# A change to a kernel

A Trainium2 kernel in raw Bass. Each change is traced through the code before it is run; then its result is given, and at the end why.

## The inputs

From the reference program:

~~~python
D_MODEL = 1024
BATCH = 1
SEQ = 256
DEPTH = 1
CHUNK = 64
D_CONV = 3 * D_MODEL // 4
CONV_WIDTH = 31
D_SSM = D_MODEL // 4
SSM_GROUP = 16
N_SSM_GROUPS = D_SSM // SSM_GROUP
SSM_STATE = 64
D_IN = 2 * D_CONV + D_SSM + 2 * D_MODEL
N_EXPERTS = 32
TOP_K = 4
D_FF_EXPERT = D_MODEL
SWIGLU_LIMIT = 7.0
SWIGLU_ALPHA = 1.702
MOE_BLOCK = 256
NORM_EPS = 1e-6
kernel_name = "hybrid_conformer_s5_moe_block"
_drawn_inputs = setup_inputs
def setup_inputs(seed: int = 0) -> dict:
    key = jax.random.key(seed)
    ks = jax.random.split(key, 32)
    f32 = jnp.float32
    L, D, G, P, H = DEPTH, D_MODEL, N_SSM_GROUPS, SSM_STATE, SSM_GROUP
    E, F = N_EXPERTS, D_FF_EXPERT
    def nrm(k, shape, scale):
        return jax.random.normal(k, shape, f32) * scale
    log_step = jax.random.uniform(ks[9], (L, G), f32, math.log(1e-3), math.log(1e-1))
    a_re = -0.5 + nrm(ks[7], (L, G, P), 0.01)
    a_im = math.pi * jnp.arange(P, dtype=f32)[None, None, :] + nrm(ks[8], (L, G, P), 0.01)
    return {
        "x": nrm(ks[0], (BATCH, SEQ, D), 1.0),
        "norm_mix_g": 1.0 + nrm(ks[1], (L, D), 0.05),
        "w_in": nrm(ks[2], (L, D, D_IN), D ** -0.5),
        "conv_w": nrm(ks[3], (L, CONV_WIDTH, D_CONV), CONV_WIDTH ** -0.5),
        "conv_b": nrm(ks[4], (L, D_CONV), 0.02),
        "conv_ln_g": 1.0 + nrm(ks[5], (L, D_CONV), 0.05),
        "conv_ln_b": nrm(ks[6], (L, D_CONV), 0.02),
        "w_conv_out": nrm(ks[10], (L, D_CONV, D), D_CONV ** -0.5),
        "ssm_a_re": a_re,
        "ssm_a_im": a_im,
        "ssm_log_step": log_step,
        "ssm_b_re": nrm(ks[11], (L, G, P, H), (2 * H) ** -0.5),
        "ssm_b_im": nrm(ks[12], (L, G, P, H), (2 * H) ** -0.5),
        "ssm_c_re": nrm(ks[13], (L, G, H, P), (2 * P) ** -0.5),
        "ssm_c_im": nrm(ks[14], (L, G, H, P), (2 * P) ** -0.5),
        "ssm_d": nrm(ks[15], (L, D_SSM), 1.0),
        "w_ssm_glu": nrm(ks[16], (L, D_SSM, D_SSM), D_SSM ** -0.5),
        "b_ssm_glu": nrm(ks[17], (L, D_SSM), 0.02),
        "w_ssm_out": nrm(ks[18], (L, D_SSM, D), D_SSM ** -0.5),
        "w_out": nrm(ks[19], (L, D, D), D ** -0.5),
        "norm_ffn_g": 1.0 + nrm(ks[20], (L, D), 0.05),
        "w_router": nrm(ks[21], (L, D, E), D ** -0.5),
        "b_router": nrm(ks[22], (L, E), 0.01),
        "w_gate_up": nrm(ks[23], (L, E, D, 2 * F), D ** -0.5),
        "b_gate_up": nrm(ks[24], (L, E, 2 * F), 0.02),
        "w_down": nrm(ks[25], (L, E, F, D), F ** -0.5),
        "b_down": nrm(ks[26], (L, E, D), 0.02),
        "norm_final_g": 1.0 + nrm(ks[27], (D,), 0.05),
    }
def setup_inputs(seed=0):
    import zlib
    import numpy as np
    out = dict(_drawn_inputs(seed))
    spreads = {}
    factors = {'conv_ln_b': 2.916,
     'ssm_a_re': 64.0,
     'b_ssm_glu': 7.726,
     'b_gate_up': 5.38,
     'b_down': 6.171,
     'ssm_a_im': 2.75,
     'ssm_b_re': 4.07,
     'ssm_b_im': 5.884,
     'ssm_c_re': 3.614,
     'ssm_c_im': 3.244}
    for name, (base, spread) in spreads.items():
        noise = np.random.default_rng([zlib.crc32(name.encode()), seed]).standard_normal(out[name].shape)
        drawn = base * np.exp(spread * noise) if base else spread * noise
        out[name] = __import__('jax').numpy.asarray(drawn.astype(out[name].dtype))
    for name, factor in factors.items():
        out[name] = (out[name] * factor).astype(out[name].dtype)
    return out
~~~

## The kernel

This version passes the check below. Parts that the changes do not touch are left out, as marked.

~~~python
import itertools
import numpy as np
import concourse.bass as bass
from concourse import mybir
from contextlib import ExitStack
F32 = mybir.dt.float32
BF16 = mybir.dt.bfloat16
I32 = mybir.dt.int32
U32 = mybir.dt.uint32
ALU = mybir.AluOpType
ACT = mybir.ActivationFunctionType
AX = mybir.AxisListType
D = 1024
T = 256
TT = T // 128
KD = D // 128
DC = 768
KC = DC // 128
W = 31
DS = 256
G, P, H = 16, 64, 16
ST = G * P // 128
E = 32
TOPK = 4
FF = 1024
CAP = 64
MORE = T // CAP - 1
EPS = 1e-6
CH = 2048
SLOTS = 24
PER = 12
# ... lines 32 to 36 left out
C2 = float(np.float32(np.round((TWO_PI - C1) * 2 ** 20) / 2 ** 20))
C3 = float(TWO_PI - C1 - C2)
ROUND = 12582912.0
SCAN_TAPS = 8
# ... lines 41 to 47 stand in the diff
AGAIN_STEPS = 6
MORE_STEPS = MORE * BLOCK_STEPS + AGAIN_STEPS
def build(nc, x, norm_mix_g, w_in, conv_w, conv_b, conv_ln_g, conv_ln_b, w_conv_out,
          ssm_a_re, ssm_a_im, ssm_log_step, ssm_b_re, ssm_b_im, ssm_c_re, ssm_c_im, ssm_d,
          w_ssm_glu, b_ssm_glu, w_ssm_out, w_out, norm_ffn_g, w_router, b_router,
          w_gate_up, b_gate_up, w_down, b_down, norm_final_g, out):
    with ExitStack() as ctx:
        def sb(name, shape, dt=F32):
            return ctx.enter_context(nc.sbuf_tensor(name, shape, dt))
        def sem(name):
            return ctx.enter_context(nc.semaphore(name))
        ring = sb("ring", [128, SLOTS * CH])
        def at(slot, n, off=0):
            return ring[:, slot * CH + off:slot * CH + off + n]
        def grid(ap, *dims):
            names = "abcd"[:len(dims)]
            sizes = {c: d for c, d in zip(names[1:], dims[1:])}
            return ap.rearrange(f"p ({' '.join(names)}) -> p {' '.join(names)}", **sizes)
# ... lines 66 to 81 left out
        PADT = T + W - 1
# ... lines 83 to 102 left out
        area = sb("area", [128, 3584])
        hT = grid(area[:, 0:2048], KD, T)
        uT = grid(area[:, 2048:2560], 2, T)
        q_pool = grid(area[:, 2560:3072], 2, T)
        diag = grid(area[:, 2688:2944], TT, 128)
        rstd_all = area[:, 3072:3328]
        sig_a = grid(area[:, 3072:3584], 2, T)
        mean, rstdc = area[:, 3072:3328], area[:, 3328:3584]
# ... lines 111 to 118 stand in the diff
        gate = sb("gate", [128, TT, E + 1])
        pick = sb("pick", [128, TT, CAP])
# ... lines 121 to 128 stand in the diff
        numf = spread[0:1, :, :, :].rearrange("p t d s -> p (t d s)")[:, 0:3 * E + 1]
        late = spread[:, :, :, :].rearrange("p t d s -> p (t d s)")
        par = late[:, 0:54]
        taps = grid(late[:, 54:54 + KC * W], KC, W)
# ... lines 133 to 146 left out
        bank = [ctx.enter_context(nc.psum_tensor(f"bank{i}", [128, 512], F32)) for i in range(8)]
# ... lines 148 to 154 left out
        ss, rstd, ss4 = sm[:, 0:2], sm[:, 2:4], sm[:, 4:8]
        top_sum, neg_top = sm[:, 8:10], sm[:, 10:12]
# ... lines 157 to 166 left out
        wconv_in = sem("wconv_in")
        wssm_in = sem("wssm_in")
        wout_in = sem("wout_in")
        ffn_in = sem("ffn_in")
# ... lines 171 to 177 stand in the diff
        consts = sem("consts")
        params_pe = sem("params_pe")
        params_sb = sem("params_sb")
        x_sq = sem("x_sq")
# ... lines 182 to 243 left out
        gmT_sb = sem("gmT_sb")
        nums_ready = sem("nums_ready")
        biasb_ready = sem("biasb_ready")
        pick_ready = sem("pick_ready")
        h_pe = sem("h_pe")
        h_row = sem("h_row")
        hT_pe = sem("hT_pe")
        h_T = sem("h_T")
        chunk_used = sem("chunk_used")
        g_clip = sem("g_clip")
        g_sig = sem("g_sig")
        act_ready = sem("act_ready")
        spT_pe = sem("spT_pe")
        spT_sb = sem("spT_sb")
        aT_pe = sem("aT_pe")
        a_T = sem("a_T")
        y_row = sem("y_row")
        spread_ready = sem("spread_ready")
        lin_ready = sem("lin_ready")
        swi = sem("swi")
        passed = sem("passed")
        step = sem("step")
        x2_pe = sem("x2_pe")
# ... lines 267 to 273 stand in the diff
        dn_v = w_down[0].rearrange("e (p k) n -> e p k n", p=128)
        @block.sync
        def _(sp):
            for t in range(TT):
# ... lines 278 to 280 left out
            for src, n in ((norm_mix_g, 8), (conv_b, 6), (conv_ln_g, 6), (conv_ln_b, 6), (ssm_d, 2), (b_ssm_glu, 2)):
                sp.dma_start(par_rows[r0:r0 + n, :], src[0].rearrange("(k p) -> k p", p=128)).then_inc(par_in, 16)
                r0 += n
            for src in (ssm_a_re, ssm_a_im):
                sp.dma_start(par_rows[r0:r0 + ST, :], src[0].rearrange("(t g) p -> t (g p)", g=2)).then_inc(par_in, 16)
# ... lines 286 to 294 left out
            for ri, src in enumerate((ssm_b_re, ssm_b_im)):
                sp.dma_start(ssb[:, ri, :, :], src[0].rearrange("(t g) p h -> (g p) t h", g=2)).then_inc(ssm_in, 16)
            for ri, src in enumerate((ssm_c_re, ssm_c_im)):
                sp.dma_start(cld[:, ri, :, :], src[0].rearrange("(c g) h p -> (g h) c p", c=2)).then_inc(c_in, 16)
# ... lines 299 to 309 left out
            def load(e, j, half, n=1, signal=None):
                room = at(half * PER + j, n * CH)
                c = j - KD
                if c < 0:
                    src, dst = gu_v[e, :, j:j + n, :], grid(room, n, CH)
                else:
                    src, dst = dn_v[e, :, 2 * c:2 * c + 2 * n, :], grid(room, 2 * n, D)
                sp.dma_start(dst, src).then_inc(quad_in[(half * PER + j) // 4] if signal is None else signal, 16)
            sp.wait_ge(y_pe, ST)
            sp.dma_start(gffn, norm_ffn_g.to_broadcast([128, D])).then_inc(ffn_in, 16)
# ... lines 320 to 333 left out
            for h in range(2):
                sp.dma_start(bdown[h], b_down[0, :, h * 512:h * 512 + 512]).then_inc(down_in, 16)
# ... lines 336 to 344 left out
            for j in (1, 2, 3, 4):
                sp.wait_ge(wout_used, j)
                load(1, j, 1)
            load(1, 5, 1)
            sp.wait_ge(logits_pe, TT)
            load(1, 6, 1)
            sp.wait_ge(top8, TT)
            load(1, 7, 1)
            sp.wait_ge(gates_ready, TT)
# ... lines 354 to 383 stand in the diff
        def _(pool):
            own = [0]
            def link(ins):
                own[0] += 1
                ins.then_inc(pool_own, 1)
                pool.wait_ge(pool_own, own[0])
            g = nc.gpsimd
            link(g.memset(ident[:, :], 0.0))
# ... lines 392 to 412 left out
            for ri in range(2):
                for ct in range(2):
                    ins = g.tensor_tensor(grid(at(23, 128, (2 * ct + ri) * 128), 2, P),
                                          cld[:, ri, ct, :].unsqueeze(1).to_broadcast([128, 2, P]),
                                          pmask[:, ri, :].unsqueeze(2).to_broadcast([128, 2, P]), ALU.mult)
            ins.then_inc(raw_ready, 1)
# ... lines 419 to 426 left out
            for ri in range(2):
                for ct in range(2):
                    ins = g.tensor_tensor(grid(at(11, 128, (2 * ct + ri) * 128), 4, 2, H),
                                          bbar[:, ri, 4 * ct:4 * ct + 4, :].unsqueeze(2).to_broadcast([128, 4, 2, H]),
                                          hmask.unsqueeze(1).unsqueeze(3).to_broadcast([128, 4, 2, H]), ALU.mult)
            ins.then_inc(raw_ready, 1)
# ... lines 433 to 472 left out
            g.memset(gate[:, :, E:E + 1], 0.0).then_inc(consts, 1)
# ... lines 474 to 478 left out
        def _(act):
# ... lines 480 to 482 left out
            for t in range(TT):
                act.wait_ge(x_in[t], 16)
                s.activation(squares[:, t, :], x_sb[:, t, :], ACT.Square, accum_out=ss[:, t:t + 1]).then_inc(x_sq, 1)
            act.wait_ge(var_x, 1)
            s.activation(rstd, ss, ACT.Sqrt).then_inc(std_x, 1)
            act.wait_ge(params_pe, 1)
            s.activation(par[:, :], bank[7][:, 0:54], ACT.Copy).then_inc(params_sb, 1)
            act.wait_ge(spread_pe, 1)
            s.activation(rstd_all, bank[6][:, 0:T], ACT.Copy).then_inc(rstd_sb, 1)
# ... lines 492 to 505 left out
            def take(n):
                c = ORDER[n]
                src = win_bank(n)[:, :]
                act.wait_ge(win_pe, n + 1)
                if c in (3, 4, 5):
                    if c > 3:
                        act.wait_ge(win_dve, c - 3)
                    s.activation(sig_a, grid(src, 2, T), ACT.Sigmoid).then_inc(win_act, 1)
                elif c == 6:
                    s.activation(uT, grid(src, 2, T), ACT.Copy).then_inc(win_act, 1)
                elif c < 11:
                    s.activation(gateC[:, 2 * (c - 7):2 * (c - 7) + 2, :], grid(src, 2, T), ACT.Sigmoid).then_inc(win_act, 1)
                else:
                    s.activation(gateS[:, 2 * (c - 11):2 * (c - 11) + 2, :], grid(src, 2, T), ACT.Sigmoid).then_inc(win_act, 1)
            def bu_copy(t):
# ... lines 521 to 523 left out
                s.activation(bu[t % 2], grid(bank[t % 2][:, :], 2, T), ACT.Copy).then_inc(bu_sb, 1)
            act.wait_ge(rawT_pe, 1)
            s.activation(cT, grid(bank[0][:, :], 2, 2, 128), ACT.Copy).then_inc(rawT_sb, 1)
            take(2)
            act.wait_ge(rawT_pe, 2)
            s.activation(bT, grid(bank[1][:, :], 2, 2, 128), ACT.Copy).then_inc(rawT_sb, 1)
# ... lines 530 to 544 left out
            for k in range(KC):
                act.wait_ge(centred, k + 1)
                s.activation(silu[:, k, :], conv[:, k, :], ACT.Square).then_inc(conv_sq, 1)
# ... lines 548 to 552 left out
            s.activation(rstdc, rstdc, ACT.Sqrt).then_inc(std_c, 1)
# ... lines 554 to 557 left out
            for t in range(TT):
# ... lines 559 to 562 left out
                for h in (1, 0):
                    if h == 0:
                        act.wait_ge(h_ready, 2 * t + 1)
                    s.activation(area[:, 512 * h:512 * h + 512], bank[2 * t + h][:, :], ACT.Square,
                                 accum_out=ss4[:, 2 * t + h:2 * t + h + 1]).then_inc(x1_sq, 1)
                act.wait_ge(h2T_pe, 2 * t + 1)
                s.activation(h2T[:, t, 0:4, :], grid(bank[4 + 2 * t][:, :], 4, 128), ACT.Copy).then_inc(h2T_act, 1)
                act.wait_ge(var_h, t + 1)
                s.activation(rstd[:, t:t + 1], ss[:, t:t + 1], ACT.Sqrt).then_inc(std_h, 1)
                act.wait_ge(top8, t + 1)
                s.activation(pe4[:, t, :], v8[:, t, 0:TOPK], ACT.Exp, bias=neg_top[:, t:t + 1],
                             accum_out=top_sum[:, t:t + 1]).then_inc(probs, 1)
            def h_row_copy():
# ... lines 576 to 645 stand in the diff
            own = [0]
            def link(ins):
                own[0] += 1
                ins.then_inc(dve_own, 1)
                dve.wait_ge(dve_own, own[0])
            def var_of_sum(n):
                return v.tensor_scalar(ss, ss, 1.0 / n, EPS, ALU.mult, ALU.add)
            dve.wait_ge(x_sq, TT)
            var_of_sum(D).then_inc(var_x, 1)
# ... lines 655 to 657 left out
            for t in range(TT):
                v.tensor_scalar(diag[:, t, :], ident[:, :], rstd[:, t:t + 1], None, ALU.mult).then_inc(diag_ready, 1)
# ... lines 660 to 668 left out
            v.tensor_scalar(kk, kk, -ROUND, None, ALU.add).then_inc(dve_th, 1)
# ... lines 670 to 675 left out
            v.tensor_scalar(ra, ra, -1.0, TWO_PI / 4, ALU.mult, ALU.add).then_inc(dve_rr, 1)
# ... lines 677 to 701 left out
            v.tensor_tensor(bbar[:, 1, :, :], bbar[:, 1, :, :], btmp[:, :, :], ALU.add).then_inc(dve_f, 1)
# ... lines 703 to 709 left out
            def gated_half(m):
# ... lines 711 to 716 left out
                ins = v.tensor_tensor(vT[:, m, W - 1:PADT], sig_a[:, m, :], half_bank[1][m], ALU.mult)
                if m == 0:
                    link(ins)
                else:
                    ins.then_inc(win_dve, 1)
                    dve.wait_ge(win_dve, 1)
            last_tap = {}
            def tap(k, w):
                src, acc = vT[:, k, w:w + T], bank[2][:, k % 2 * T:k % 2 * T + T]
                if w == 0:
                    if k >= 2:
                        dve.wait_ge(conv_done, k - 1)
                    ins = v.tensor_scalar(acc, src, taps[:, k, 0:1], p_cb[:, k:k + 1], ALU.mult, ALU.add)
                else:
                    dve.wait_ge(dve_own, last_tap[k])
                    ins = v.scalar_tensor_tensor(conv[:, k, :] if w == W - 1 else acc, src, taps[:, k, w:w + 1], acc,
                                                 ALU.mult, ALU.add)
                if w == W - 1:
                    ins.then_inc(conv_done, 1)
                else:
                    own[0] += 1
                    last_tap[k] = own[0]
                    ins.then_inc(dve_own, 1)
# ... lines 740 to 758 left out
            for t in range(ST):
# ... lines 760 to 772 left out
                v.tensor_tensor(xs[t % NX][:, 1, :], xs[t % NX][:, 1, :], zz[:, 0, :], ALU.add).then_inc(states, 1)
# ... lines 774 to 789 left out
            v.tensor_scalar(rstdc, bank[1][:, 0:T], 1.0 / DC, EPS, ALU.mult, ALU.add).then_inc(var_c, 1)
# ... lines 791 to 799 left out
            v.tensor_copy(biasb[0:32, :], bias32[0:32, :]).then_inc(biasb_ready, 1)
# ... lines 801 to 806 left out
            for j in range(4):
                dve.wait_ge(conv_pe, j + 1)
                link(v.tensor_tensor(gateC[:, 2 * j:2 * j + 2, :], gateC[:, 2 * j:2 * j + 2, :],
                                     grid(bank[4 + j][:, :], 2, T), ALU.mult))
                v.tensor_tensor(gateC[:, 2 * j:2 * j + 2, :], gateC[:, 2 * j:2 * j + 2, :], gateS[:, 2 * j:2 * j + 2, :],
                                ALU.add).then_inc(mixed, 1)
# ... lines 813 to 824 stand in the diff
                    if h == 1:
                        dve.wait_ge(x1_sq, 2 * t + 1)
                    p, c = slice(h * 64, h * 64 + 64), slice(h * 512, h * 512 + 512)
                    v.tensor_tensor(dst[:, p, :], grid(gffn[:, c], 64, KD), grid(bank[2 * t + h][:, :], 64, KD),
                                    ALU.mult).then_inc(h_ready, 1)
            def gates(t):
                dve.wait_ge(probs, t + 1)
                link(v.reciprocal(top_sum[:, t:t + 1], top_sum[:, t:t + 1]))
# ... lines 833 to 835 left out
                v.tensor_reduce(gate[:, t, 0:E], selv[:, t].rearrange("p k e -> p e k"), AX.X, ALU.add).then_inc(gates_ready, 1)
# ... lines 837 to 839 left out
            for t in range(TT):
# ... lines 841 to 846 left out
                row_var(t).then_inc(var_h, 1)
# ... lines 848 to 854 left out
                v.tensor_scalar(neg_top[:, t:t + 1], v8[:, t, 0:1], -1.0, None, ALU.mult).then_inc(top8, 1)
# ... lines 856 to 859 left out
                v.tensor_reduce(mask[:, t, :], selv[:, t].rearrange("p k e -> p e k"), AX.X, ALU.add).then_inc(mask_ready, 1)
# ... lines 861 to 866 left out
            def picks(e, slot, buf):
                for t in range(TT):
                    v.tensor_scalar(pick[:, t, :], slot, rank[:, t, bass.ds(e, 1)], rstd[:, t:t + 1], ALU.is_equal, ALU.mult)
                return v.tensor_copy(onehot[:, buf, :], esel[:, bass.ds(e, 1)].to_broadcast([96, CAP]))
            def spreads(e, slot):
                both = slot.unsqueeze(1).to_broadcast([128, 2, CAP])
                for t in range(TT):
                    last = v.tensor_scalar(spread[:, t, :, :], both, rank[:, t, bass.ds(e, 1)], gate[:, t, bass.ds(e, 1)],
                                           ALU.is_equal, ALU.mult)
                return last
            def clip_gate():
                return v.tensor_scalar(gc, bank[4][:, :], 7.0, None, ALU.min)
            def clip_lin():
                return v.tensor_scalar(lc, bank[5][:, :], 7.0, -7.0, ALU.min, ALU.max)
            def lin_times_gate():
                return v.scalar_tensor_tensor(lc, lc, 1.0, gc, ALU.add, ALU.mult)
            def times_sigmoid():
                return v.tensor_tensor(gc.rearrange("a (k p) -> a p k", k=KD), grid(lc, 64, KD), grid(sg, 64, KD), ALU.mult)
            first = iota[:, 0:CAP]
            picks(0, first, 0).then_inc(pick_ready, 1)
            gates(1)
            over_f, upto, before_f = numf[:, 0:E], numf[:, E + 1:2 * E + 1], numf[:, 2 * E + 1:3 * E + 1]
            link(v.tensor_scalar(over_f, bank[5][0:1, 2 * E:3 * E], float(CAP), None, ALU.is_gt))
            link(v.tensor_tensor_scan(upto, over_f, over_f, 0.0, ALU.add, ALU.bypass))
            link(v.tensor_tensor(before_f, upto, over_f, ALU.subtract))
            v.tensor_copy(nums[:, 0:E], over_f).then_inc(step, 1)
            v.tensor_copy(nums[:, E:2 * E], before_f)
            v.tensor_copy(nums[:, 2 * E:2 * E + 1], upto[:, E - 1:E]).then_inc(nums_ready, 1)
# ... lines 895 to 943 stand in the diff
            pe.wait_ge(consts, 1)
            for t in range(TT):
                pe.wait_ge(x_in[t], 16)
                for k in range(KD):
                    tr(bank[k // 2][:, (k % 2) * T + t * 128:(k % 2) * T + t * 128 + 128],
                       x_sb[:, t, k * 128:k * 128 + 128], ident[:, :])
            pe.wait_ge(par_in, 16 * 9)
            pe.wait_ge(ls_rows, 1)
            tr(bank[7][:, 0:54], par_rows[:, :], ident[0:54, 0:54]).then_inc(params_pe, 1)
# ... lines 953 to 1127 left out
            mm(bank[5][0:1, 2 * E:3 * E], ones[:, 0:1], mask[:, 1, :], start=False, stop=True).then_inc(cum_pe, 1)
            stay_warm(WARM[3], 4)
            def down_bias(n):
                return mm(bank[n][:, :], gmT[:, n // 2 * 128:n // 2 * 128 + 128], bdown[n % 2],
                          start=False, stop=False, skip_group_check=True)
# ... lines 1133 to 1142 left out
            def act_transposes():
                for k in range(KD):
                    for h in range(2):
                        r, c = slice(64 * h, 64 * h + 64), slice(k * 64, k * 64 + 64)
                        last = mm(bank[4][r, c], gc[r, c], ident[r, r], start=True, stop=True)
                return last
            def spread_transposes():
                for t in range(TT):
# ... lines 1151 to 1160 stand in the diff
                for b in range(2):
                    for h in range(2):
                        mm(bank[4 + b][64 * h:64 * h + 64, :], onehot[:, buf, :], biasb[:, (2 * b + h) * 512:(2 * b + h + 1) * 512],
                           start=True, stop=False)
                for k in range(KD):
                    if uses is not None:
                        arrived(half, k, uses)
                    w = at(half * PER + k, CH)
                    for b in range(2):
                        for h in range(2):
                            last = mm(bank[4 + b][64 * h:64 * h + 64, :], heT[:, k % 4, k // 4 * 64:k // 4 * 64 + 64],
                                      w[:, b * FF + h * 512:b * FF + h * 512 + 512], start=False, stop=(k == KD - 1))
# ... lines 1173 to 1195 stand in the diff
                if not first:
                    pe.wait_ge(spT_sb, e)
                gate_up(half, half, uses)
# ... lines 1199 to 1222 stand in the diff
                            pe.wait_ge(step, o)
                            scatter().then_inc(step, 1)
                            pe.wait_ge(step, o + 2)
                            gather().then_inc(step, 1)
                            pe.wait_ge(step, o + 4)
                            transposes(hrow, 7)
                            spread_transposes().then_inc(step, 1)
                            pe.wait_ge(step, o + 6)
                            gate_up(half, half).then_inc(step, 1)
                            pe.wait_ge(step, o + 11)
                            tr(bank[7][:, 0:128], ident[:, :], ident[:, :])
                            act_transposes().then_inc(step, 1)
                            pe.wait_ge(step, o + 13)
                            down(half).then_inc(step, 1)
                        a = before * MORE_STEPS + MORE * BLOCK_STEPS + 1
                        pe.wait_ge(step, a)
                        scatter().then_inc(step, 1)
                        pe.wait_ge(step, a + 2)
                        gather().then_inc(step, 1)
                        pe.wait_ge(step, a + 4)
                        transposes(hrow, 7).then_inc(step, 1)
                        pe.wait_ge(step, a + 6)
                        pe.sem_inc(passed, 1)
            def loads_of(e, g):
                ends = itertools.accumulate(EARLY[e])
                return sum(1 for n in ends if 4 * g < n <= 4 * g + 4)
            first_loads = 64, 64, 64
            later = [[first_loads[g] + 16 * (loads_of(half, g) + loads_of(half + 2, g) - 2) for g in range(3)] for half in range(2)]
            pe.wait_ge(pick_ready, 1)
# ... lines 1252 to 1258 stand in the diff
            pe.wait_ge(gmT_sb, 1)
# ... lines 1260 to 1285 stand in the diff
                for h in range(2):
                    last = scatter_half(2 * t + h, stop=True)
                last.then_inc(x2_pe, 1)
_INS = ["x", "norm_mix_g", "w_in", "conv_w", "conv_b", "conv_ln_g", "conv_ln_b", "w_conv_out",
# ... lines 1290 to 1302 left out
~~~

## The check

Each version is built for the chip and then run in the instruction-level simulator with its race detector on. The run must end, and the outputs must be finite and agree with the reference within bounds. A version can fail by a data race, a semaphore race, a deadlock, NaN or inf, wrong values, a read of memory that it has not written, or a refusal by the build. The simulator fills memory that was never written with NaN and refuses most reads of bytes that still belong to an earlier tile.

## Change 1, to the kernel above

~~~diff
--- before.py
+++ after.py
@@ -41,7 +41,7 @@
 LEAD = 10
 EARLY = (1, 1, 1, 1, 1, 1, 1, 1, 1, 1, 2), (2, 2, 2, 2, 2, 2), (2, 2, 2, 2, 4), (2, 2, 4, 4)
 MIDDLE = 4, 4, 4
-LAST = 4, 2, 2, 1, 1, 1, 1
+END = {E - 3: (4, 2, 2, 4), E - 2: (4, 2, 1, 1, 1, 1, 1, 1), E - 1: (2, 2, 2, 1, 1, 1, 1, 1, 1)}
 WARM = 8, 2, 6, 3
 LEVELS = 8
 BLOCK_STEPS = 15
@@ -111,8 +111,10 @@
         gc, sg, lc = area[:, 0:512], area[:, 512:1024], area[:, 1024:1536]
         actT = grid(area[:, 1536:2048], KD, 64)
         hrow, yrow = area[:, 2048:2560], area[:, 2560:3072]
-        bdown = area[0:E, 1536:2048], area[0:E, 2560:3072]
         heT = grid(area[:, 3072:3584], 4, 128)
+        act_2 = grid(area[:, 1024:1536], KD, 64)
+        yrow_2 = area[:, 3072:3584]
+        spT_2 = grid(area[:, 2048:2304], TT, 128)
         ident = sb("ident", [128, 128])
         iota = sb("iota", [128, T], BF16)
         rank = sb("rank", [128, TT, E + 1])
@@ -121,8 +123,11 @@
         ones = pick[:, :, :].rearrange("p t s -> p (t s)")
         spread = sb("spread", [128, TT, 2, CAP])
         spT = sb("spT", [128, TT, 128])
-        gmT = spT[0:E, :, :].rearrange("e t p -> e (t p)")
-        biasb = sb("biasb", [96, 4 * 512], BF16)
+        gm_sb = sb("gm_sb", [128, T])
+        gmT = gm_sb[96:128, :]
+        biases = sb("biases", [128, 2 * 512])
+        biasb = biases[0:96, :].bitcast(BF16)
+        bdown = biases[96:128, 0:512], biases[96:128, 512:1024]
         esel = sb("esel", [96, E + 1], BF16)
         onehot = sb("onehot", [96, 2, CAP], BF16)
         nums = sb("nums", [1, 2 * E + 1], I32)
@@ -171,7 +176,7 @@
         down_in = sem("down_in")
         fin_in = sem("fin_in")
         quad_in = [sem(f"quad_in{i}") for i in range(SLOTS // 4)]
-        end_in = [sem(f"end_in{i}") for i in range(len(LAST))]
+        end_in = {e: [sem(f"end{e}_in{i}") for i in range(len(parts))] for e, parts in END.items()}
         stored = sem("stored")
         dve_own = sem("dve_own")
         pool_own = sem("pool_own")
@@ -267,7 +272,10 @@
         x2_sq = sem("x2_sq")
         var_f = sem("var_f")
         std_f = sem("std_f")
-        o_ready = sem("o_ready")
+        by_gain = sem("by_gain")
+        rstd_f = sem("rstd_f")
+        o_dve = sem("o_dve")
+        o_act = sem("o_act")
         block = ctx.enter_context(nc.Block())
         win_v = w_in[0].rearrange("(k p) n -> p k n", p=128)
         gu_v = w_gate_up[0].rearrange("e (p k) n -> e p k n", p=128)
@@ -354,30 +362,47 @@
             load(1, 8, 1)
             sp.wait_ge(nums_ready, 1)
             any_more = sp.value_load(nums[0:1, 2 * E:2 * E + 1], min_val=0, max_val=E)
-            def refill(e, half, parts, signals=None):
+            def more_done(e):
                 with sp.If(any_more > 0):
                     over = sp.value_load(nums[0:1, bass.ds(e, 1)], min_val=0, max_val=1)
                     with sp.If(over > 0):
                         before = sp.value_load(nums[0:1, bass.ds(e + E, 1)], min_val=0, max_val=E)
                         sp.wait_ge(step, before * MORE_STEPS + MORE_STEPS + 1)
                         sp.sem_inc(passed, 1)
+            def refill(e, half, parts):
+                more_done(e)
                 j = 0
-                for p, n in enumerate(parts):
+                for n in parts:
                     sp.wait_ge(chunk_used, e * PER + j + n)
-                    load(e + 2, j, half, n, None if signals is None else signals[p])
+                    load(e + 2, j, half, n)
+                    j += n
+            def refill_end(e, first, last):
+                j = 0
+                for n, signal in zip(END[e], end_in[e]):
+                    if first <= j < last:
+                        sp.wait_ge(chunk_used, (e - 2) * PER + j + n)
+                        load(e, j, e % 2, n, signal)
                     j += n
             for e, parts in enumerate(EARLY):
                 refill(e, e % 2, parts)
-            with sp.Fori(len(EARLY) // 2, E // 2 - 2) as i:
+            with sp.Fori(len(EARLY) // 2, E // 2 - 3) as i:
                 for half in range(2):
                     refill(i * 2 + half, half, MIDDLE)
-            refill(E - 4, 0, MIDDLE)
-            refill(E - 3, 1, LAST, end_in)
-            sp.wait_ge(chunk_used, E * PER - PER)
+            refill(E - 6, 0, MIDDLE)
+            more_done(E - 5)
+            refill_end(E - 3, 0, PER)
+            more_done(E - 4)
+            refill_end(E - 2, 0, KD)
+            more_done(E - 3)
+            refill_end(E - 1, 0, KD)
+            refill_end(E - 2, KD, PER)
+            refill_end(E - 1, KD, PER)
+            sp.wait_ge(chunk_used, (E - 2) * PER + KD)
+            more_done(E - 2)
             sp.dma_start(at(0, D), norm_final_g.unsqueeze(0).to_broadcast([128, D])).then_inc(fin_in, 16)
             for t in range(TT):
                 for h in range(2):
-                    sp.wait_ge(o_ready, 2 * t + h + 1)
+                    sp.wait_ge(o_act if h else o_dve, t + 1)
                     sp.dma_start(out[0, t * 128:t * 128 + 128, h * 512:h * 512 + 512], at(1 + t, 512, h * 512)).then_inc(stored, 16)
             sp.wait_ge(stored, 16 * 2 * TT)
         @block.gpsimd
@@ -576,70 +601,90 @@
                 return s.activation(hrow, bank[6][:, :], ACT.Copy)
             def h_T_copy():
                 return s.activation(heT, grid(bank[7][:, :], 4, 128), ACT.Copy)
-            def a_T_copy():
-                return s.activation(actT, grid(bank[4][:, :], KD, 64), ACT.Copy)
-            def y_row_copy():
-                return s.activation(yrow, bank[6][:, :], ACT.Copy)
+            def a_T_copy(dst=actT):
+                return s.activation(dst, grid(bank[4][:, :], KD, 64), ACT.Copy)
+            def y_row_copy(dst=yrow, b=6):
+                return s.activation(dst, bank[b][:, :], ACT.Copy)
             def sigmoid():
                 return s.activation(sg, gc, ACT.Sigmoid, scale=1.702)
-            def spread_copy():
-                return s.activation(spT[:, :, :], grid(bank[5][:, 0:T], 2, 128), ACT.Copy)
+            def spread_copy(dst=spT):
+                return s.activation(dst[:, :, :], grid(bank[5][:, 0:T], 2, 128), ACT.Copy)
             act.wait_ge(h_pe, 1)
             h_row_copy().then_inc(h_row, 1)
             act.wait_ge(gmT_pe, 1)
-            s.activation(gmT, bank[4][0:E, 0:T], ACT.Copy).then_inc(gmT_sb, 1)
+            s.activation(gmT, bank[4][96:128, 0:T], ACT.Copy).then_inc(gmT_sb, 1)
             act.wait_ge(hT_pe, 1)
             h_T_copy().then_inc(h_T, 1)
             act.wait_ge(nums_ready, 1)
             any_more = act.value_load(nums[0:1, 2 * E:2 * E + 1], min_val=0, max_val=E)
-            with act.Fori(0, E // 2) as i:
+            def activate(e):
+                act.wait_ge(g_clip, e + 1)
+                sigmoid().then_inc(g_sig, 1)
+            def copy_next(e, act_dst=actT, spread_dst=spT):
+                act.wait_ge(h_pe, e + 2)
+                h_row_copy().then_inc(h_row, 1)
+                act.wait_ge(aT_pe, e + 1)
+                a_T_copy(act_dst).then_inc(a_T, 1)
+                act.wait_ge(hT_pe, e + 2)
+                h_T_copy().then_inc(h_T, 1)
+                act.wait_ge(spT_pe, e + 1)
+                spread_copy(spread_dst).then_inc(spT_sb, 1)
+            def more_blocks(e):
+                with act.If(any_more > 0):
+                    over = act.value_load(nums[0:1, bass.ds(e, 1)], min_val=0, max_val=1)
+                    with act.If(over > 0):
+                        before = act.value_load(nums[0:1, bass.ds(e + E, 1)], min_val=0, max_val=E)
+                        with act.Fori(0, MORE) as b:
+                            o = before * MORE_STEPS + b * BLOCK_STEPS + 1
+                            act.wait_ge(step, o + 3)
+                            h_row_copy().then_inc(step, 1)
+                            act.wait_ge(step, o + 5)
+                            h_T_copy()
+                            spread_copy().then_inc(step, 1)
+                            act.wait_ge(step, o + 8)
+                            sigmoid().then_inc(step, 1)
+                            act.wait_ge(step, o + 12)
+                            a_T_copy().then_inc(step, 1)
+                            act.wait_ge(step, o + 14)
+                            y_row_copy().then_inc(step, 1)
+                        a = before * MORE_STEPS + MORE * BLOCK_STEPS + 1
+                        act.wait_ge(step, a + 3)
+                        h_row_copy().then_inc(step, 1)
+                        act.wait_ge(step, a + 5)
+                        h_T_copy().then_inc(step, 1)
+                        act.wait_ge(step, a + 6)
+                        act.sem_inc(passed, 1)
+            with act.Fori(0, E // 2 - 1) as i:
                 for half in range(2):
                     e = i * 2 + half
-                    act.wait_ge(g_clip, e + 1)
-                    sigmoid().then_inc(g_sig, 1)
-                    act.wait_ge(h_pe, e + 2)
-                    h_row_copy().then_inc(h_row, 1)
-                    act.wait_ge(aT_pe, e + 1)
-                    a_T_copy().then_inc(a_T, 1)
-                    act.wait_ge(hT_pe, e + 2)
-                    h_T_copy().then_inc(h_T, 1)
-                    act.wait_ge(spT_pe, e + 1)
-                    spread_copy().then_inc(spT_sb, 1)
+                    activate(e)
+                    copy_next(e)
                     act.wait_ge(chunk_used, e * PER + PER)
                     y_row_copy().then_inc(y_row, 1)
-                    with act.If(any_more > 0):
-                        over = act.value_load(nums[0:1, bass.ds(e, 1)], min_val=0, max_val=1)
-                        with act.If(over > 0):
-                            before = act.value_load(nums[0:1, bass.ds(e + E, 1)], min_val=0, max_val=E)
-                            with act.Fori(0, MORE) as b:
-                                o = before * MORE_STEPS + b * BLOCK_STEPS + 1
-                                act.wait_ge(step, o + 3)
-                                h_row_copy().then_inc(step, 1)
-                                act.wait_ge(step, o + 5)
-                                h_T_copy()
-                                spread_copy().then_inc(step, 1)
-                                act.wait_ge(step, o + 8)
-                                sigmoid().then_inc(step, 1)
-                                act.wait_ge(step, o + 12)
-                                a_T_copy().then_inc(step, 1)
-                                act.wait_ge(step, o + 14)
-                                y_row_copy().then_inc(step, 1)
-                            a = before * MORE_STEPS + MORE * BLOCK_STEPS + 1
-                            act.wait_ge(step, a + 3)
-                            h_row_copy().then_inc(step, 1)
-                            act.wait_ge(step, a + 5)
-                            h_T_copy().then_inc(step, 1)
-                            act.wait_ge(step, a + 6)
-                            act.sem_inc(passed, 1)
-            s.activation(neg_top, ident[:, 0:2], ACT.Sqrt)
+                    more_blocks(e)
+            activate(E - 2)
+            copy_next(E - 2, spread_dst=spT_2)
+            activate(E - 1)
+            act.wait_ge(spT_pe, E)
+            spread_copy().then_inc(spT_sb, 1)
+            act.wait_ge(aT_pe, E)
+            a_T_copy(act_2).then_inc(a_T, 1)
+            act.wait_ge(chunk_used, (E - 2) * PER + KD + PER)
+            y_row_copy(yrow_2).then_inc(y_row, 1)
+            act.wait_ge(chunk_used, E * PER)
+            y_row_copy(b=7).then_inc(y_row, 1)
+            more_blocks(E - 2)
+            more_blocks(E - 1)
             for t in range(TT):
                 act.wait_ge(x2_pe, t + 1)
                 for h in range(2):
-                    last = s.activation(at(4, 512, 512 * (2 * t + h)), bank[2 * t + h][:, :], ACT.Square,
-                                        accum_out=ss4[:, 2 * t + h:2 * t + h + 1])
-                last.then_inc(x2_sq, 1)
+                    s.activation(at(4, 512, 512 * (2 * t + h)), bank[2 * t + h][:, :], ACT.Square,
+                                 accum_out=ss4[:, 2 * t + h:2 * t + h + 1]).then_inc(x2_sq, 1)
+            for t in range(TT):
                 act.wait_ge(var_f, t + 1)
                 s.activation(rstd[:, t:t + 1], ss[:, t:t + 1], ACT.Sqrt).then_inc(std_f, 1)
+                act.wait_ge(rstd_f, t + 1)
+                s.activation(at(1 + t, 512, 512), at(1 + t, 512, 512), ACT.Copy, scale=rstd[:, t:t + 1]).then_inc(o_act, 1)
         @block.vector
         def _(dve):
             v = nc.vector
@@ -813,12 +858,6 @@
             def row_var(t):
                 link(v.tensor_tensor(ss[:, t:t + 1], ss4[:, 2 * t:2 * t + 1], ss4[:, 2 * t + 1:2 * t + 2], ALU.add))
                 return v.tensor_scalar(ss[:, t:t + 1], ss[:, t:t + 1], 1.0 / D, EPS, ALU.mult, ALU.add)
-            def normed(t, dst, g, ready):
-                link(v.reciprocal(rstd[:, t:t + 1], rstd[:, t:t + 1]))
-                for h in range(2):
-                    c = slice(h * 512, h * 512 + 512)
-                    last = v.scalar_tensor_tensor(dst[:, c], bank[2 * t + h][:, :], rstd[:, t:t + 1], g[:, c], ALU.mult, ALU.mult)
-                    last.then_inc(ready, 1)
             def weighed_by_k(t):
                 dst = rows[:, t, :].rearrange("a (k p) -> a p k", p=128)
                 for h in range(2):
@@ -895,49 +934,82 @@
             dve.wait_ge(nums_ready, 1)
             dve.wait_ge(gates_ready, TT)
             any_more = dve.value_load(nums[0:1, 2 * E:2 * E + 1], min_val=0, max_val=E)
-            with dve.Fori(0, E // 2) as i:
+            def pick_next(e, half):
+                dve.wait_ge(h_pe, e + 1)
+                picks(e + 1, first, 1 - half).then_inc(pick_ready, 1)
+            def gate_and_lin(e):
+                clip_gate().then_inc(g_clip, 1)
+                clip_lin().then_inc(lin_ready, 1)
+                spreads(e, first).then_inc(spread_ready, 1)
+                dve.wait_ge(lin_ready, e + 1)
+                lin_times_gate().then_inc(swi, 1)
+                dve.wait_ge(swi, e + 1)
+                dve.wait_ge(g_sig, e + 1)
+                times_sigmoid().then_inc(act_ready, 1)
+            def more_blocks(e, half):
+                with dve.If(any_more > 0):
+                    over = dve.value_load(nums[0:1, bass.ds(e, 1)], min_val=0, max_val=1)
+                    with dve.If(over > 0):
+                        before = dve.value_load(nums[0:1, bass.ds(e + E, 1)], min_val=0, max_val=E)
+                        with dve.Fori(0, MORE) as b:
+                            o = before * MORE_STEPS + b * BLOCK_STEPS + 1
+                            slot = iota[:, bass.ds(b * CAP + CAP, CAP)]
+                            dve.wait_ge(step, o + 1)
+                            picks(e, slot, half)
+                            spreads(e, slot).then_inc(step, 1)
+                            dve.wait_ge(step, o + 7)
+                            clip_lin()
+                            clip_gate().then_inc(step, 1)
+                            dve.wait_ge(step, o + 9)
+                            lin_times_gate().then_inc(step, 1)
+                            dve.wait_ge(step, o + 10)
+                            times_sigmoid().then_inc(step, 1)
+                        a = before * MORE_STEPS + MORE * BLOCK_STEPS + 1
+                        dve.wait_ge(step, a + 1)
+                        v.memset(yrow, 0.0)
+                        picks(e + 1, first, 1 - half).then_inc(step, 1)
+                        dve.wait_ge(step, a + 6)
+                        dve.sem_inc(passed, 1)
+            with dve.Fori(0, E // 2 - 1) as i:
                 for half in range(2):
                     e = i * 2 + half
-                    dve.wait_ge(h_pe, e + 1)
-                    picks(e + 1, first, 1 - half).then_inc(pick_ready, 1)
+                    pick_next(e, half)
                     dve.wait_ge(chunk_used, e * PER + KD)
-                    clip_gate().then_inc(g_clip, 1)
-                    clip_lin().then_inc(lin_ready, 1)
-                    spreads(e, first).then_inc(spread_ready, 1)
-                    dve.wait_ge(lin_ready, e + 1)
-                    lin_times_gate().then_inc(swi, 1)
-                    dve.wait_ge(swi, e + 1)
-                    dve.wait_ge(g_sig, e + 1)
-                    times_sigmoid().then_inc(act_ready, 1)
-                    with dve.If(any_more > 0):
-                        over = dve.value_load(nums[0:1, bass.ds(e, 1)], min_val=0, max_val=1)
-                        with dve.If(over > 0):
-                            before = dve.value_load(nums[0:1, bass.ds(e + E, 1)], min_val=0, max_val=E)
-                            with dve.Fori(0, MORE) as b:
-                                o = before * MORE_STEPS + b * BLOCK_STEPS + 1
-                                slot = iota[:, bass.ds(b * CAP + CAP, CAP)]
-                                dve.wait_ge(step, o + 1)
-                                picks(e, slot, half)
-                                spreads(e, slot).then_inc(step, 1)
-                                dve.wait_ge(step, o + 7)
-                                clip_lin()
-                                clip_gate().then_inc(step, 1)
-                                dve.wait_ge(step, o + 9)
-                                lin_times_gate().then_inc(step, 1)
-                                dve.wait_ge(step, o + 10)
-                                times_sigmoid().then_inc(step, 1)
-                            a = before * MORE_STEPS + MORE * BLOCK_STEPS + 1
-                            dve.wait_ge(step, a + 1)
-                            v.memset(yrow, 0.0)
-                            picks(e + 1, first, 1 - half).then_inc(step, 1)
-                            dve.wait_ge(step, a + 6)
-                            dve.sem_inc(passed, 1)
+                    gate_and_lin(e)
+                    more_blocks(e, half)
+            pick_next(E - 2, 0)
+            dve.wait_ge(chunk_used, (E - 2) * PER + KD)
+            gate_and_lin(E - 2)
+            dve.wait_ge(chunk_used, (E - 2) * PER + 2 * KD)
+            gate_and_lin(E - 1)
+            more_blocks(E - 2, 0)
+            more_blocks(E - 1, 1)
+            def times_gain(t):
+                for h in range(2):
+                    ins = v.tensor_tensor(at(1 + t, 512, 512 * h), bank[2 * t + h][:, :], at(0, 512, 512 * h), ALU.mult)
+                ins.then_inc(by_gain, 1)
+            def var_of_halves(t):
+                a, b = ss4[:, 2 * t:2 * t + 1], ss4[:, 2 * t + 1:2 * t + 2]
+                dve.wait_ge(x2_sq, 2 * t + 1)
+                link(v.tensor_scalar(a, a, 1.0 / D, EPS, ALU.mult, ALU.add))
+                dve.wait_ge(x2_sq, 2 * t + 2)
+                v.tensor_scalar(ss[:, t:t + 1], b, 1.0 / D, a, ALU.mult, ALU.add).then_inc(var_f, 1)
+            def scaled_out(t):
+                dve.wait_ge(std_f, t + 1)
+                v.reciprocal(rstd[:, t:t + 1], rstd[:, t:t + 1]).then_inc(rstd_f, 1)
+                dve.wait_ge(rstd_f, t + 1)
+                v.tensor_scalar(at(1 + t, 512), at(1 + t, 512), rstd[:, t:t + 1], None, ALU.mult).then_inc(o_dve, 1)
             dve.wait_ge(fin_in, 16)
-            for t in range(TT):
-                dve.wait_ge(x2_sq, t + 1)
-                row_var(t).then_inc(var_f, 1)
-                dve.wait_ge(std_f, t + 1)
-                normed(t, at(1 + t, D), at(0, D), o_ready)
+            dve.wait_ge(x2_pe, 1)
+            times_gain(0)
+            var_of_halves(0)
+            dve.wait_ge(x2_pe, 2)
+            times_gain(1)
+            dve.wait_ge(by_gain, 1)
+            scaled_out(0)
+            var_of_halves(1)
+            dve.wait_ge(by_gain, 2)
+            scaled_out(1)
         @block.tensor
         def _(pe):
             mm, tr = nc.tensor.matmul, nc.tensor.transpose
@@ -1151,10 +1223,10 @@
                     last = tr(bank[5][:, t * 128:t * 128 + 128], spread[:, t, :, :].rearrange("p a b -> p (a b)"), ident[:, :])
                 return last
             def arrived(half, j, uses):
-                if uses is LAST:
-                    starts = [sum(LAST[:p]) for p in range(len(LAST))]
+                if isinstance(uses, int):
+                    starts = [0, *itertools.accumulate(END[uses])]
                     if j in starts:
-                        pe.wait_ge(end_in[starts.index(j)], 16)
+                        pe.wait_ge(end_in[uses][starts.index(j)], 16)
                 elif j % 4 == 0:
                     pe.wait_ge(quad_in[half * 3 + j // 4], uses[j // 4])
             def gate_up(half, buf, uses=None):
@@ -1173,23 +1245,23 @@
                     if uses is not None:
                         last.then_inc(chunk_used, 1)
                 return last
-            def down(half, uses=None):
-                for k in range(KD):
+            def down(half, uses=None, ks=range(KD), src=actT, b=6):
+                for k in ks:
                     if uses is not None and k % 2 == 0:
                         arrived(half, KD + k // 2, uses)
                     w = grid(at(half * PER + KD + k // 2, CH), 2, D)
                     for h in range(2):
-                        last = mm(bank[6][64 * h:64 * h + 64, :], actT[:, k, :],
+                        last = mm(bank[b][64 * h:64 * h + 64, :], src[:, k, :],
                                   w[:, k % 2, h * 512:h * 512 + 512], start=(k == 0), stop=(k == KD - 1))
                     if uses is not None and k % 2:
                         last.then_inc(chunk_used, 1)
                 return last
-            def scatter_half(n, stop=False):
+            def scatter_half(n, stop=False, by=spT, y=yrow):
                 r = slice(n % 2 * 64, n % 2 * 64 + 64)
-                return mm(bank[n][:, :], spT[r, n // 2, :], yrow[r, :], start=False, stop=stop, skip_group_check=True)
-            def scatter():
+                return mm(bank[n][:, :], by[r, n // 2, :], y[r, :], start=False, stop=stop, skip_group_check=True)
+            def scatter(by=spT, y=yrow):
                 for n in range(4):
-                    last = scatter_half(n)
+                    last = scatter_half(n, by=by, y=y)
                 return last
             def gates_up(e, half, uses, first=False):
                 pe.wait_ge(h_T, e + 1)
@@ -1199,24 +1271,28 @@
             def fetch_next(e):
                 pe.wait_ge(pick_ready, e + 2)
                 gather().then_inc(h_pe, 1)
-            def downs(e, half, uses):
+            def turn_act(e):
                 pe.wait_ge(spread_ready, e + 1)
                 pe.wait_ge(act_ready, e + 1)
                 spread_transposes().then_inc(spT_pe, 1)
                 act_transposes().then_inc(aT_pe, 1)
+            def turn_next(e):
                 pe.wait_ge(h_row, e + 2)
                 transposes(hrow, 7).then_inc(hT_pe, 1)
+            def downs(e, half, uses):
+                turn_act(e)
+                turn_next(e)
                 pe.wait_ge(a_T, e + 1)
                 down(half, uses)
             def add_last(e):
                 pe.wait_ge(y_row, e)
                 scatter()
-            def more_blocks(e, half):
+            def more_blocks(e, half, ys):
                 with pe.If(any_more > 0):
                     over = pe.value_load(nums[0:1, bass.ds(e, 1)], min_val=0, max_val=1)
                     with pe.If(over > 0):
                         before = pe.value_load(nums[0:1, bass.ds(e + E, 1)], min_val=0, max_val=E)
-                        pe.wait_ge(y_row, e + 1)
+                        pe.wait_ge(y_row, ys)
                         pe.sem_inc(passed, 1)
                         with pe.Fori(0, MORE) as b:
                             o = before * MORE_STEPS + b * BLOCK_STEPS + 1
@@ -1252,7 +1328,7 @@
             gather().then_inc(h_pe, 1)
             pe.wait_ge(gates_ready, TT)
             for t in range(TT):
-                last = tr(bank[4][0:E, t * 128:t * 128 + 128], gate[:, t, 0:E], ident[:, :])
+                last = mm(bank[4][96:128, t * 128:t * 128 + 128], gate[:, t, 0:E], ident[:, :], start=True, stop=True)
             last.then_inc(gmT_pe, 1)
             pe.wait_ge(h_row, 1)
             transposes(hrow, 7).then_inc(hT_pe, 1)
@@ -1260,26 +1336,43 @@
             pe.wait_ge(nums_ready, 1)
             gates_up(0, 0, first_loads, first=True)
             any_more = pe.value_load(nums[0:1, 2 * E:2 * E + 1], min_val=0, max_val=E)
-            pe.wait_ge(down_in, 32)
-            for n in range(4):
-                down_bias(n)
             fetch_next(0)
             downs(0, 0, first_loads)
-            more_blocks(0, 0)
+            more_blocks(0, 0, 1)
             def expert(e, half, uses):
                 gates_up(e, half, uses)
                 add_last(e)
                 fetch_next(e)
                 downs(e, half, uses)
-                more_blocks(e, half)
+                more_blocks(e, half, e + 1)
             expert(1, 1, first_loads)
             for e in range(2, len(EARLY)):
                 expert(e, e % 2, [first_loads[g] + 16 * loads_of(e - 2, g) for g in range(3)])
-            with pe.Fori(len(EARLY) // 2, E // 2 - 1) as i:
+            pe.wait_ge(down_in, 32)
+            for n in range(4):
+                down_bias(n)
+            with pe.Fori(len(EARLY) // 2, E // 2 - 2) as i:
                 for half in range(2):
                     expert(i * 2 + half, half, [i * 16 + n for n in later[half]])
-            for half in range(2):
-                expert(E - 2 + half, half, LAST if half else [(E // 2 - 1) * 16 + n for n in later[half]])
+            expert(E - 4, 0, [(E // 2 - 2) * 16 + n for n in later[0]])
+            expert(E - 3, 1, E - 3)
+            gates_up(E - 2, 0, E - 2)
+            add_last(E - 2)
+            fetch_next(E - 2)
+            turn_act(E - 2)
+            turn_next(E - 2)
+            pe.wait_ge(a_T, E - 1)
+            gates_up(E - 1, 1, E - 1)
+            down(0, E - 2, range(4))
+            turn_act(E - 1)
+            down(0, E - 2, range(4, KD))
+            pe.wait_ge(a_T, E)
+            down(1, E - 1, range(4), act_2, 7)
+            pe.wait_ge(y_row, E - 1)
+            scatter(spT_2, yrow_2)
+            down(1, E - 1, range(4, KD), act_2, 7)
+            more_blocks(E - 2, 0, E)
+            more_blocks(E - 1, 1, E)
             pe.wait_ge(y_row, E)
             pe.wait_ge(spT_sb, E)
             for t in range(TT):
~~~

### Trace

1. Hunks in order.
- `LAST` becomes `END`, load parts for experts 29, 30, 31.
- `area`: `bdown` leaves. New aliases: `act_2` (1024:1536, over `lc`), `yrow_2` (3072:3584, over `heT`), `spT_2` (2048:2304, over `hrow`).
- `gm_sb` [128, 256] is new, with `gmT` on partitions 96:128. `biases` holds `biasb` (0:96) and `bdown` (96:128).
- `end_in`: 21 semaphores instead of 7. `o_ready` becomes `by_gain`, `rstd_f`, `o_dve`, `o_act`.
- SP: shorter loop, `refill_end`, new wait before the `norm_final_g` load, stores wait on `o_dve` or `o_act`.
- ACT: loop of 30 experts, a tail for 30 and 31, `x2_sq` per half, a scaled Copy. The dummy Sqrt goes.
- DVE: `normed` goes. New tail and final stage on banks 0 to 3.
- PE: `arrived`, `down`, `scatter` take arguments, `gmT` comes from `mm` into `bank[4][96:128]`, `down_bias` moves, the tail interleaves banks 4 to 7.

2. Space and operands. `biases` takes 4096 bytes a partition, as `biasb` did. `gm_sb` adds 1024. Other allocations stand in lines left out, so no total is formed. The new `mm` has K=128, M=32 and its output starts at partition 96. `down_bias` has both operands starting at 96. The Trainium skill (TensorE: Matmul & The Clock Gate) allows tile positions 0/32/64/96 matching the operands' start partitions, but also notes quadrant 3 as unsupported in its XBUS table. A refusal stays possible and is not shown. `gmT` is written by the ACT copy and read after `pe.wait_ge(gmT_sb, 1)`. `bdown` is read after `pe.wait_ge(down_in, 32)`.

3. Loads. SP `Fori(2, 13)` refills for e=4..25 (experts 6..27), and `refill(26)` loads 28 on `quad_in`. PE `Fori(2, 14)` runs experts 4..27 with `i * 16 + later`. Expert 28 uses i=14, the formula's next value. Part starts: 29 gives 0,4,6,8; 30 gives 0,4,6,7,8,9,10,11; 31 gives 0,2,4,6,7,8,9,10,11. Each `END` entry sums to 12, and `arrived` meets each part's semaphore once at 16.

4. Can SP and PE wait on each other? `chunk_used` in the tail: gates of 30 reach 368, gates of 31 reach 376, downs of 30 reach 378 and 380, downs of 31 reach 382 and 384. SP waits: expert 29 up to 336, gates of 30 up to 344, gates of 31 up to 356, downs of 30 up to 348, downs of 31 up to 360. All are values produced by experts 29 or earlier, which need none of the later loads. Slot 0 is rewritten after 368 and `more_done(30)`, when its readers have finished. No cycle.

5. Expert 30. `pick_next(30)` raises `pick_ready` to 32, and `fetch_next(30)` waits 32. `add_last(30)` waits `y_row` 30, the count of the ACT loop. Does `spT_2` overwrite `hrow` too early? In `copy_next`, `act.wait_ge(hT_pe, e + 2)` = 32 stands before `spread_copy`, and `hT_pe` 32 marks the transposes that read `hrow`. Closed by that wait.

6. Expert 31. `gates_up(31)` writes banks 4 and 5 after `a_T` 31, `h_T` 32 and `spT_sb` 31, which cover the ACT reads of both banks. DVE clips after `chunk_used` 376. The TensorE page states that matmuls complete in program order, so 376 also covers the earlier reads of `gc` and `spread`. `turn_act(31)` waits `act_ready` 32, which follows both clips.
- `act_2` over `lc`: written after `aT_pe` 32, which follows `act_ready` 32, the last read of `lc`. Read after `a_T` 32.
- `spT`: rewritten after `spT_pe` 32, later than the scatter of `add_last(30)`.
- Bank 6: `down(0, 30)` follows `h_row` 32. It is copied at 360+8+12 = 380, its last chunk.
- `yrow_2` over `heT`: 380 exceeds 376, the last read of `heT`. Read after `y_row` 31.
- Bank 7: written after `h_T` 32, copied to `yrow` at 384, read after `y_row` 32.
Every alias has its writer ahead of its reader.

7. Extra blocks. If expert 30 overflows, PE waits `y_row` 32 and its first `scatter()` adds expert 31's rows from `spT` and `yrow`. The closing `memset(yrow, 0.0)` makes the next scatter add zero. The sums hold. `down_bias` with `start=False` adds into banks 0 to 3 between expert 3's downs and expert 4's gates, and the order of addition changes only rounding.

8. Removed blocks. The dummy Sqrt carried no wait. The old DVE final loop carried `dve.wait_ge(x2_sq, t + 1)` and `dve.wait_ge(std_f, t + 1)` ahead of `normed`. With `x2_sq` raised after both squares, these kept the DVE reads of `bank[2 * t + h]` behind the ACT reads.

9. What separates those readers now? ACT: `act.wait_ge(x2_pe, t + 1)`, then Square on `bank[0]`, then `bank[1]`, all 128 partitions. DVE: `dve.wait_ge(fin_in, 16)`, `dve.wait_ge(x2_pe, 1)`, then `times_gain(0)` reads `bank[0][:, :]` and `bank[1][:, :]`. The first `x2_sq` wait sits in `var_of_halves(0)`, after `times_gain(0)`. ACT waits on nothing from DVE until `var_f`. `fin_in` comes from a DMA and orders neither engine against the other. Both engines are released by the same increment, onto the same bank, in the same order h=0, 1.

10. Is read against read harmless? The Trainium skill (PSUM — Partial Sum Buffer) states that two engines on one bank and quadrant at once raise a collision error, ScalarE read with VectorE read included, and that colliding readers get wrong data. The mixer stage guards this same pair: ACT runs `for h in (1, 0)` with `act.wait_ge(h_ready, 2 * t + 1)`, and DVE has `dve.wait_ge(x1_sq, 2 * t + 1)`. The new final stage has no such guard. For t=1, `times_gain(1)` follows `x2_sq` 2 and `x2_pe` 2 only, while the squares on banks 2 and 3 raise `x2_sq` to 3 and 4. Those banks are unordered too.

11. Rest of the final stage. `var_of_halves` waits `x2_sq` 1,2 then 3,4 and gives a/D+EPS+b/D. `scaled_out(t)` follows `by_gain` t+1 and `std_f`. The ACT Copy waits `rstd_f` t+1, which DVE raises after its `by_gain` wait, so its half of slot 1+t is written. The stores wait `o_dve` and `o_act` at t+1. The chain `var_f`, `std_f`, `rstd_f` has no cycle: ACT needs `x2_pe` 2 from PE alone before its first Sqrt.

12. Weighing. The expert tail closes on every count, alias and bank. A build refusal over partition 96 or space would come first, but no printed line establishes it. The unordered ACT and DVE reads of banks 0 and 1 after `x2_pe` 1 exist on every schedule, and those of banks 2 and 3 follow. The run should reach the final stage and fail there with a PSUM bank conflict on `bank[0]`.

Verdict before the run: it fails with a data race (chance of passing: 9 in 100).

### Result

The version failed with a data race.

~~~text
PsumBankConflict: PSUM bank conflict (core 0): Activation READ(bank0) and the earlier DVE READ(bank0) both use PSUM bank 0, partitions 0-31, and nothing orders them: the earlier instruction is DVE instruction #647 and engine Activation is only synchronized with DVE instructions through #646.
Prior Instruction I-2669 : DVE TensorTensor wait:S[x2_pe]>=1 out=[dt.float32@ring_set+2048:[[49152, 128], [1, 512]]] in=[dt.float32@bank0_set:[[512, 128], [1, 512]], dt.float32@ring_set:[[49152, 128], [1, 512]]] op=AluOpType.mult 
Current Instruction I-1483 : ACT Activation wait:S[x2_pe]>=1 out=[dt.float32@ring_set+8192:[[49152, 128], [1, 512]], dt.float32@sm_set+4:[[12, 128], [1, 1]]] in=[dt.float32@bank0_set:[[512, 128], [1, 512]], 0, 1, 0] func=ActivationFunctionType.Square  update:S[x2_sq]++1
~~~

## Trying a fix

Steps 9 and 10 found this. Activation I-1483 is the Square on bank0, DVE I-2669 is `times_gain(0)`; both wait only for `x2_pe` 1. DVE #647 is therefore unordered for ACT, which knows DVE through #646. Banks 1 to 3 share the slip; opposite half orders with cross waits cure all four.

~~~diff
--- before.py
+++ after.py
@@ -679,4 +679,6 @@
                 act.wait_ge(x2_pe, t + 1)
                 for h in range(2):
+                    if h == 1:
+                        act.wait_ge(by_gain, 2 * t + 1)
                     s.activation(at(4, 512, 512 * (2 * t + h)), bank[2 * t + h][:, :], ACT.Square,
                                  accum_out=ss4[:, 2 * t + h:2 * t + h + 1]).then_inc(x2_sq, 1)
@@ -986,7 +988,9 @@
             more_blocks(E - 1, 1)
             def times_gain(t):
-                for h in range(2):
-                    ins = v.tensor_tensor(at(1 + t, 512, 512 * h), bank[2 * t + h][:, :], at(0, 512, 512 * h), ALU.mult)
-                ins.then_inc(by_gain, 1)
+                for h in (1, 0):
+                    if h == 0:
+                        dve.wait_ge(x2_sq, 2 * t + 1)
+                    v.tensor_tensor(at(1 + t, 512, 512 * h), bank[2 * t + h][:, :], at(0, 512, 512 * h),
+                                    ALU.mult).then_inc(by_gain, 1)
             def var_of_halves(t):
                 a, b = ss4[:, 2 * t:2 * t + 1], ss4[:, 2 * t + 1:2 * t + 2]
@@ -1006,8 +1010,8 @@
             dve.wait_ge(x2_pe, 2)
             times_gain(1)
-            dve.wait_ge(by_gain, 1)
+            dve.wait_ge(by_gain, 2)
             scaled_out(0)
             var_of_halves(1)
-            dve.wait_ge(by_gain, 2)
+            dve.wait_ge(by_gain, 4)
             scaled_out(1)
         @block.tensor
~~~

ACT squares banks 0 and 2 before DVE reads them, through `x2_sq` 1 and 3. DVE multiplies banks 1 and 3 before ACT reads them, through `by_gain` 1 and 3. Each engine's first half needs nothing from the other, so no cycle forms. `scaled_out` now waits for counts 2 and 4, and `var_of_halves` keeps its order of squares. A value fault or a race that this message hid remains possible, but the traced tail closes, so a pass is likely. Chance of passing: 88 in 100.

The patched version passed the check.

The patched version passed the check, so the run confirms that no conflict remains on banks 0 to 3 and that the crossed waits do not deadlock; it was not run on a chip. The patch cures the fault. It gives up only the freedom of each engine to start its second half in a pair of banks without the other; the change's final stage stays. The waits for 2 and 4 were not run alone. That each first half needs nothing from the other engine holds for t=0 only: in program order, ACT's Square on bank 2 stands behind its wait for `by_gain` 1, and DVE's multiply of bank 3 behind its wait for `x2_sq` 2. Both counts come from t=0, so there is still no cycle.

## Why change 1 failed

The rule comes from the Trainium skill (PSUM — Partial Sum Buffer), and the message agrees: two engines may not access one bank and quadrant at once, reads included. In the kernel before the change, `dve.wait_ge(x2_sq, t + 1)` stood ahead of `normed`, and `x2_sq` was raised after both squares.

A chip would be harmed: that page reports error 1004 and mostly wrong data for overlapping readers.

The trace in hindsight. The trace's forecast was right. Steps 8 to 10 decided it, and they hold.

The second conflict named in step 10, on banks 2 and 3, was not reached in the failing run; the patched version orders those banks with the waits at 3. The doubts of step 2, over space and partition 96, are settled for the build, which accepted both; on a chip, not run. Step 2 left the space total open because of left-out lines. Steps 6 and 7 leaned on the unprinted `gather` and `transposes`. The message's number, DVE instruction #647, leaves no room for extra blocks: step 7's overflow path for expert 30 did not run in the failing run.

To carry over. When a change moves one engine's access to a PSUM bank ahead of the wait that kept it behind another engine's access, check that a semaphore still orders the two wherever they share a bank and a quadrant. Waiting on the same matmul semaphore does not order two readers, and two reads at the same time collide as well.
